# A change to a kernel

A Trainium2 kernel in Tile. Each change is traced through the code before it is run; then its result is given, and at the end why.

## The inputs

From the reference program:

~~~python
D_MODEL = 1024
BATCH = 1
SEQ = 1024
DEPTH = 1
DEC_BATCH = 1
DEC_SEQ = 4096
PAST_LEN = 128
HEAD_DIM = 64
N_HEADS = 8
KV_HEADS = 2
GROUP = N_HEADS // KV_HEADS
D_ATTN = N_HEADS * HEAD_DIM
D_KV = KV_HEADS * HEAD_DIM
D_CONV = D_MODEL // 2
CONV_GROUPS = 8
D_MIX = D_ATTN + D_CONV
WINDOW = 128
BLOCK = 128
KEY_SPAN = BLOCK + 2 * WINDOW
CONV_K = 31
CONV_PAD = (CONV_K - 1) // 2
PROJ_WIDTH = D_ATTN + 2 * D_KV + D_ATTN + 2 * D_CONV + D_CONV
SPLITS = (D_ATTN, D_ATTN + D_KV, D_ATTN + 2 * D_KV, 2 * D_ATTN + 2 * D_KV,
          2 * D_ATTN + 2 * D_KV + 2 * D_CONV)
EPS = 1e-6
NEG = -1e30
kernel_name = "hymba_swa_conformer_encoder"
_drawn_inputs = setup_inputs
def setup_inputs(seed: int = 0) -> dict:
    key = jax.random.key(seed)
    ks = jax.random.split(key, 12)
    f32 = jnp.float32
    x_prompt = jax.random.normal(ks[0], (BATCH, SEQ, D_MODEL), f32)
    x_sample = jax.random.normal(ks[1], (DEC_BATCH, DEC_SEQ, D_MODEL), f32)
    norm_g = 1.0 + 0.02 * jax.random.normal(ks[2], (DEPTH, D_MODEL), f32)
    w_in = jax.random.normal(ks[3], (DEPTH, D_MODEL, PROJ_WIDTH), f32) * D_MODEL ** -0.5
    attn_sink = 0.5 * jax.random.normal(ks[4], (DEPTH, N_HEADS), f32)
    dw_w = jax.random.normal(ks[5], (DEPTH, CONV_K, D_CONV), f32) * CONV_K ** -0.5
    dw_b = 0.02 * jax.random.normal(ks[6], (DEPTH, D_CONV), f32)
    conv_ln_g = 1.0 + 0.02 * jax.random.normal(ks[7], (DEPTH, D_CONV), f32)
    conv_ln_b = 0.02 * jax.random.normal(ks[8], (DEPTH, D_CONV), f32)
    w_out = jax.random.normal(ks[9], (DEPTH, D_MIX, D_MODEL), f32) * D_MIX ** -0.5
    final_g = 1.0 + 0.02 * jax.random.normal(ks[10], (D_MODEL,), f32)
    return {"x_prompt": x_prompt, "x_sample": x_sample, "norm_g": norm_g, "w_in": w_in,
            "attn_sink": attn_sink, "dw_w": dw_w, "dw_b": dw_b, "conv_ln_g": conv_ln_g,
            "conv_ln_b": conv_ln_b, "w_out": w_out, "final_g": final_g}
def setup_inputs(seed=0):
    import zlib
    import numpy as np
    out = dict(_drawn_inputs(seed))
    spreads = {}
    factors = {'norm_g': 6.787,
     'attn_sink': 8.0,
     'dw_b': 18.662,
     'conv_ln_g': 34.932,
     'conv_ln_b': 35.617,
     'final_g': 8.497}
    for name, (base, spread) in spreads.items():
        noise = np.random.default_rng([zlib.crc32(name.encode()), seed]).standard_normal(out[name].shape)
        drawn = base * np.exp(spread * noise) if base else spread * noise
        out[name] = __import__('jax').numpy.asarray(drawn.astype(out[name].dtype))
    for name, factor in factors.items():
        out[name] = (out[name] * factor).astype(out[name].dtype)
    return out
~~~

## The kernel

This version passes the check below. Parts that the changes do not touch are left out, as marked.

~~~python
import math
from contextlib import ExitStack
import concourse.bass as bass
import concourse.tile as tile
from concourse import mybir
from concourse._compat import with_exitstack
from concourse.masks import make_identity
F16 = mybir.dt.float16
F32 = mybir.dt.float32
F32R = mybir.dt.float32r
I32 = mybir.dt.int32
AF = mybir.ActivationFunctionType
ALU = mybir.AluOpType
AX = mybir.AxisListType
P = 128
D = 1024
KD = D // P
H = 8
DH = 64
G = 512
NB = G // P
TAPS = 31
SIDE = 4
PAD = 15
HALO = P + PAD
HW = HALO + G + PAD
EPS = 1e-6
XSCALE = 2.0 ** 8
VSCALE = 2.0 ** -17
GAMMA = 2.0 ** 35
PSCALE = 2.0 ** 14
MSCALE = 2.0 ** -45
LNMAX = 23.0
NT_A = 10
NT_B = 12
T_K, T_V, T_Q, T_G = 0, 1, 2, 6
INF = float("inf")
class Buf:
    def __init__(self, tag, make, t=None):
        self.tag, self.make, self.t = tag, make, t
        self.state, self.left, self.last, self.live = {}, 0, 0.0, make is None
class Op:
    __slots__ = ("eng", "cost", "fn", "prio", "seq", "ndep", "succ", "ready", "start", "end", "alloc", "bufs", "add")
class Plan:
    LAT = {"PE": 0.0, "ACT": 90.0, "DVE": 70.0, "POOL": 60.0, "SP": 0.0}
    CROSS = 200.0
    DRAIN = 200.0
    NEAR = 30.0
    def __init__(self, tc):
        self.tc, self.ops, self.seq, self.shift = tc, [], 0, 0.0
        self.free = {e: 0.0 for e in self.LAT}
        self.dma = 0.0
        self.slots, self.queue = {}, {}
    def buf(self, pool, shape, dtype, tag, bufs):
        b = Buf(tag, True)
        n = self.seq
        b.make = lambda: pool.tile(shape, dtype, tag=tag, name=f"{tag}_{n}", bufs=bufs)
        if tag not in self.slots:
            self.slots[tag], self.queue[tag] = [0.0] * bufs, []
        return b
    def hold(self, *bufs):
        for b in bufs:
            b.left += 1
    def drop(self, *bufs):
        for b in bufs:
            b.left -= 1
    def op(self, eng, cost, fn, r=(), w=(), add=False):
        o = Op()
        o.add = add
        self.seq += 1
        o.eng, o.cost, o.fn, o.seq, o.prio = eng, cost, fn, self.seq, self.seq + self.shift
        o.succ, o.ready, o.end, o.start, o.alloc, o.bufs = [], 0.0, None, None, [], []
        deps = set()
        for items, write in ((r, False), (w, True)):
            for it in items:
                b, key = it if isinstance(it, tuple) else (it, None)
                if b.make and not b.state:
                    self.queue[b.tag].append(b)
                for k, (wr, rd) in b.state.items():
                    if key is None or k is None or k == key:
                        if wr is not None:
                            deps.add(wr)
                        if write:
                            deps.update(rd)
                if write:
                    if key is None:
                        b.state = {None: (o, [])}
                    else:
                        b.state[key] = (o, [])
                else:
                    b.state.setdefault(key, (None, []))[1].append(o)
                if b not in o.bufs:
                    o.bufs.append(b)
                    b.left += 1
        deps.discard(o)
        o.ndep = 0
        for d in deps:
            if d.end is None:
                d.succ.append(o)
                o.ndep += 1
            else:
                o.ready = max(o.ready, self._arrive(d, o))
        self.ops.append(o)
        return o
    def _arrive(self, d, o):
        if d.eng == o.eng:
            return d.end + self.LAT[d.eng]
        return d.end + self.CROSS + (self.DRAIN if d.eng == "PE" else 0.0)
    def _avail(self, o):
        t, taken = o.ready, {}
        for b in o.bufs:
            if b.live:
                continue
            s, n = self.slots[b.tag], taken.get(b.tag, 0)
            if len(s) <= n or self.queue[b.tag][n] is not b:
                return INF
            t = max(t, sorted(s)[n])
            taken[b.tag] = n + 1
        return t
    def flush(self):
        cand = {e: [o for o in self.ops if o.eng == e and o.ndep == 0] for e in self.free}
        left, order = len(self.ops), []
        while left:
            best = None
            for e, c in cand.items():
                f = self.free[e]
                for o in c:
# ... lines 128 to 130 left out
                    k = (max(s, f + self.NEAR), o.prio)
                    if best is None or k[0] < best[0][0] or (k[0] == best[0][0] and e == best[2].eng and k[1] < best[0][1]):
                        best = (k, s, o)
            if best is None:
# ... lines 135 to 139 left out
            if o.add:
                self.free["POOL"] = s + 1200.0
                self.dma = max(self.dma, s + 1500.0) + o.cost
                o.end = self.dma + 3000.0
            elif o.eng == "SP":
                self.free["SP"] = s + 60.0
                self.dma = max(self.dma, s + 1200.0) + o.cost
                o.end = self.dma + 1700.0
            else:
                self.free[o.eng] = o.end = s + o.cost
            for b in o.bufs:
                if not b.live:
                    b.live = True
                    o.alloc.append(b)
                    self.slots[b.tag].remove(min(self.slots[b.tag]))
                    self.queue[b.tag].pop(0)
            for b in o.bufs:
                b.left -= 1
                b.last = max(b.last, o.end)
                if b.left == 0 and b.tag in self.slots:
                    self.slots[b.tag].append(b.last + self.CROSS)
            for n in o.succ:
                n.ndep -= 1
                n.ready = max(n.ready, self._arrive(o, n))
                if n.ndep == 0:
                    cand[n.eng].append(n)
            order.append(o)
        with self.tc.manual_schedule():
            for o in sorted(order, key=lambda o: (o.start, o.seq)):
                for b in o.alloc:
                    b.t = b.make()
                o.fn()
        self.ops = []
def c_act(n, aps=0):
    return 93.0 + 0.834 * n + 93.0 * min(aps, 1) + 50.0 * max(aps - 1, 0)
def c_dve(n, aps=0):
    return 69.0 + n / 0.96 + 61.0 * aps
def c_dve2(n, aps=0):
    return 69.0 + n / 1.92 + 61.0 * aps
@with_exitstack
def hymba_kernel(ctx, tc, x_p, x_s, w_in, norm_g, sink, dw_w, vecs, w_out, final_g, dist, y_p, y_s):
    nc = tc.nc
    V, S, T, GP = nc.vector, nc.scalar, nc.tensor, nc.gpsimd
    PSUM = bass.MemoryType.PSUM
    pl = Plan(tc)
    seqs = [(x_p, y_p, x_p.shape[0]), (x_s, y_s, x_s.shape[0])]
    groups = []
    for si, (_, _, L) in enumerate(seqs):
        for g in range(L // G):
            groups.append((si, g, L // G))
    NG = len(groups)
    def pool(stack, name, side="left", space=None):
        kw = {} if space is None else {"space": space}
        return stack.enter_context(tc.tile_pool(name=name, bufs=1, side=side, reuse_waits="tile", **kw))
    cst = pool(ctx, "cst")
    dram = ctx.enter_context(tc.tile_pool(name="dram", bufs=1, space=bass.MemoryType.DRAM))
    psq = pool(ctx, "psq", space=PSUM)
    def perm(shape, dtype, name):
        return Buf(None, None, cst.tile(shape, dtype, name=name))
    def dbuf(shape, dtype, tag):
        return Buf(None, None, dram.tile(shape, dtype, tag=tag, name=tag))
    def dma(dst, src, nbytes, r, w):
        pl.op("SP", nbytes / 326.0, lambda: nc.sync.dma_start(dst(), src()), r=r, w=w)
    def dma_add(dst, src, nbytes, r, w):
        pl.op("POOL", nbytes / 180.0, lambda: nc.gpsimd.dma_start(dst(), src(), accum_op=ALU.add), r=r, w=w, add=True)
    def dma_t(dst, src, nbytes, r, w):
        pl.op("SP", nbytes / 177.0, lambda: nc.sync.dma_start(dst(), src(), transpose=True), r=r, w=w)
    ident = cst.tile([P, P], F32, name="ident")
    make_identity(nc, ident)
    ones = cst.tile([1, P], F32, name="ones")
    V.memset(ones, 1.0)
    ng = perm([P, KD], F32, "ng")
    vec_b = perm([P, 3, 4], F32, "vec_sb")
    taps_b = perm([P, 4, TAPS], F32, "taps")
# ... lines 214 to 216 left out
    sink_b = perm([P, H], F32, "sink_sb")
    rsc_b = perm([P, KD], F32, "rsc")
    wmx_b = perm([P, KD], F32, "wmx")
    gsc_b = perm([P, 4], F32, "gsc")
    inv_b = perm([P, 1], F32, "inv")
# ... lines 222 to 228 left out
    def small(pl_pool, n, tag, bufs=4, dt=F32, p=P):
        return pl.buf(pl_pool, [p, n], dt, tag, bufs)
# ... lines 231 to 234 left out
        cur, view = yi, (lambda b: b.t.bitcast(F32))
# ... lines 236 to 238 left out
            def step(cur=cur, view=view, a=a, b=b, y=y):
                pl.op(eng, cost + 80, lambda: en.tensor_scalar(a.t, view(cur), view(cur), v.t, ALU.mult, ALU.mult), [cur, v], [a])
                pl.op(eng, cost - 20, lambda: en.tensor_scalar(b.t, a.t, -0.5, 1.5, ALU.mult, ALU.add), [a], [b])
                pl.op(eng, cost, lambda: en.tensor_scalar(y.t, view(cur), b.t, None, ALU.mult), [cur, b], [y])
            step()
            cur, view = y, (lambda b: b.t)
    def rsqrt_neg(sp, dst, v, eng):
# ... lines 246 to 248 left out
        cur, view = yi, (lambda b: b.t.bitcast(F32))
        for it, c in enumerate((-3.0, -12.0, -768.0)):
            a = small(sp, 1, "rn_a", 2)
            y = dst if it == 2 else small(sp, 1, "rn_y", 2)
            def step(cur=cur, view=view, a=a, y=y, c=c):
                pl.op(eng, cost, lambda: en.tensor_scalar(a.t, view(cur), view(cur), v.t, ALU.mult, ALU.mult), [cur, v], [a])
                pl.op(eng, cost, lambda: en.tensor_scalar(y.t, a.t, c, view(cur), ALU.add, ALU.mult), [cur, a], [y])
            step()
            cur, view = y, (lambda b: b.t)
    def load_w(c, early):
        if early:
            tag = ("pe", "sg", "pe", "sg", "pe", "qst", "pe", "qst", "pe", "qst")[c]
            w = pl.buf(pat, [P, KD, P], F32, tag, {"pe": 3, "sg": 2, "qst": 2}[tag])
        else:
            w = pl.buf(pxA, [P, KD, P], F32, "xb", 2)
        dma(lambda: w.t, lambda: w_in[c], 524288, [x16[0]] if 8 <= c < NT_A else [], [w])
        if c in (3, 5, 6, 7):
            def by_k():
                for k in range(KD):
                    S.activation(w.t[:, k], w.t[:, k], AF.Copy, scale=ng.t[:, k : k + 1])
            pl.op("ACT", 2340, by_k, [ng, w], [w])
            return w
        en, cost = (V, 1200) if c < T_G else (GP, 2100)
        pl.op("DVE" if c < T_G else "POOL", cost, lambda: en.tensor_tensor(w.t, w.t, ng.t[:, :, None].to_broadcast([P, KD, P]), ALU.mult), [ng, w], [w])
        return w
    def scale_w(c, ws, early):
        n = len(ws)
        mx = small(smx, 4, "w_mx", 2)
        for i, w in enumerate(ws):
            pl.op("DVE", 1140, lambda w=w, i=i: V.tensor_reduce(mx.t[:, i : i + 1], w.t, AX.XY, ALU.max, apply_absolute_value=True), [w], [(mx, i)])
        if n > 1:
            mr = small(smx, 1, "w_mr", 1)
            pl.op("DVE", 105, lambda: V.tensor_reduce(mr.t, mx.t[:, :n], AX.X, ALU.max), [mx], [mr])
        else:
            mr = mx
        ptag, pn = "s", 3
        pt = pl.buf(psA, [P, 4, P], F32, ptag, pn)
        pl.op("PE", 110, lambda: T.transpose(pt.t[0:1, 0, :], mr.t[:, 0:1], ident), [mr], [pt])
        m1, e2 = small(smx, 1, "w_m1", 2, p=1), small(smx, 2, "w_e2", 2, p=1)
        def power():
            V.tensor_reduce(m1.t, pt.t[0:1, 0, :], AX.X, ALU.max)
            V.tensor_scalar(m1.t, m1.t, 1e-12 if c in (T_K, T_Q) else 1e-30, None, ALU.max)
            V.tensor_scalar(e2.t[:, 0:1].bitcast(I32), m1.t.bitcast(I32), 0x7F800000, None, ALU.bitwise_and)
            V.tensor_scalar(e2.t[:, 1:2].bitcast(I32), e2.t[:, 0:1].bitcast(I32), 0x7F800000, None, ALU.bitwise_xor)
        pl.op("DVE", 760, power, [pt], [m1, e2])
        pb = pl.buf(psA, [P, 4, P], F32, ptag, pn)
        pl.op("PE", 230, lambda: T.matmul(pb.t[:, 0, 0:2], ones, e2.t, start=True, stop=True), [e2], [pb])
        sg = small(smx, 1, "w_sg", 2)
        def scales():
            V.tensor_scalar(sg.t, pb.t[:, 0, 1:2], 2.0 ** 12, None, ALU.mult)
            V.tensor_scalar(ucol[:, c : c + 1], pb.t[:, 0, 0:1], 2.0 ** -13 / XSCALE, None, ALU.mult)
            if c >= T_G:
                V.tensor_scalar(ucolh[:, c : c + 1], pb.t[:, 0, 0:1], 2.0 ** -14 / XSCALE, None, ALU.mult)
        pl.op("DVE", 280, scales, [pb], [sg, (ucol_b, c), (ucolh_b, c)])
        return sg
    def split_early(c, w, sg):
        w16 = pl.buf(wtsA, [P, 2, KD, P], F16, f"wA{c}", 1)
        pl.op("ACT", c_act(1024, 1), lambda: S.activation(w16.t[:, 0], w.t, AF.Copy, scale=sg.t), [w, sg], [w16])
        pl.op("DVE", c_dve(1024, 1), lambda: V.scalar_tensor_tensor(w16.t[:, 1], w.t, sg.t, w16.t[:, 0], ALU.mult, ALU.subtract), [w, sg, w16], [w16])
        return w16
    def split_late(c):
        w = load_w(c, False)
        sg = scale_w(c, [w], False)
        w16 = pl.buf(pxA, [P, 2, KD, P], F16, "xt", 2)
        pl.op("ACT", c_act(1024, 1), lambda: S.activation(w.t, w.t, AF.Copy, scale=sg.t), [w, sg], [w])
        pl.op("ACT", c_act(1024), lambda: S.activation(w16.t[:, 0], w.t, AF.Copy), [w], [w16])
        pl.op("POOL", 2200, lambda: GP.tensor_tensor(w16.t[:, 1], w.t, w16.t[:, 0], ALU.subtract), [w, w16], [w16])
        wd = dbuf([P, 2 * KD * P], F16, f"wd{c}")
        dma(lambda: wd.t, lambda: w16.t.rearrange("p a k c -> p (a k c)"), 524288, [w16], [wd])
        return wd
    def row_scales():
        ga, ba, pw = small(smx, 4, "rs_ga", 1), small(smx, 4, "rs_ba", 1), small(smx, 4, "rs_pw", 1)
        c = NT_A + 8
        rsc, gsc = rsc_b.t, gsc_b.t
        pl.op("DVE", 105, lambda: V.scalar_tensor_tensor(ga.t, vec_sb[:, 1], -1.0, vec_sb[:, 1], ALU.mult, ALU.max), [vec_b], [ga])
        pl.op("DVE", 105, lambda: V.scalar_tensor_tensor(ba.t, vec_sb[:, 2], -1.0, vec_sb[:, 2], ALU.mult, ALU.max), [vec_b], [ba])
        pl.op("DVE", 105, lambda: V.scalar_tensor_tensor(ga.t, ga.t, LNMAX, ba.t, ALU.mult, ALU.add), [ga, ba], [ga])
        pl.op("DVE", 105, lambda: V.tensor_tensor(ga.t, ga.t, ucol[:, c : c + 4], ALU.mult), [ga] + [(ucol_b, c + i) for i in range(4)], [ga])
        pl.op("DVE", 105, lambda: V.tensor_scalar(ga.t, ga.t, 2.0 ** 31, 1e-30, ALU.mult, ALU.max), [ga], [ga])
        pl.op("DVE", 105, lambda: V.tensor_scalar(pw.t.bitcast(I32), ga.t.bitcast(I32), 0x7F800000, None, ALU.bitwise_and), [ga], [pw])
        pl.op("DVE", 105, lambda: V.tensor_scalar(gsc.bitcast(I32), pw.t.bitcast(I32), 0x7F800000, None, ALU.bitwise_xor), [pw], [gsc_b])
        pl.op("DVE", 105, lambda: V.tensor_scalar(gsc, gsc, 2.0 ** 13, None, ALU.mult), [gsc_b], [gsc_b])
        pl.op("DVE", 105, lambda: V.tensor_scalar(rsc[:, 4:8], pw.t, 2.0 ** -14, None, ALU.mult), [pw], [(rsc_b, 1)])
        pl.op("DVE", 105, lambda: V.tensor_scalar(rsc[:, 0:4], ucolh[:, T_G : T_G + 4], ucol[:, T_V : T_V + 1], 1.0 / (VSCALE * PSCALE * MSCALE), ALU.mult, ALU.mult), [(ucolh_b, T_G + i) for i in range(4)] + [(ucol_b, T_V)], [(rsc_b, 0)])
    def max_wout(k):
        w = pl.buf(pxA, [P, D], F32, "xb", 2)
        dma(lambda: w.t, lambda: w_out[:, k, :], 524288, [], [w])
        pl.op("DVE", 1130, lambda: V.tensor_reduce(wmx_b.t[:, k : k + 1], w.t, AX.X, ALU.max, apply_absolute_value=True), [w], [(wmx_b, k)])
    def scale_wout():
        mr = small(smx, 1, "w_mr", 1)
        pl.op("DVE", 105, lambda: V.tensor_tensor(wmx_b.t, wmx_b.t, rsc_b.t, ALU.mult), [wmx_b, rsc_b], [wmx_b])
        pl.op("DVE", 105, lambda: V.tensor_reduce(mr.t, wmx_b.t, AX.X, ALU.max), [wmx_b], [mr])
        pt, pb = (pl.buf(psA, [P, 4, P], F32, "s", 3) for _ in range(2))
        pl.op("PE", 110, lambda: T.transpose(pt.t[0:1, 0, :], mr.t[:, 0:1], ident), [mr], [pt])
        m1, e2 = small(smx, 1, "w_m1", 2, p=1), small(smx, 2, "w_e2", 2, p=1)
        pl.op("DVE", 210, lambda: V.tensor_reduce(m1.t, pt.t[0:1, 0, :], AX.X, ALU.max), [pt], [m1])
        pl.op("DVE", 105, lambda: V.tensor_scalar(m1.t, m1.t, 1e-30, None, ALU.max), [m1], [m1])
        pl.op("DVE", 105, lambda: V.tensor_scalar(e2.t[:, 0:1].bitcast(I32), m1.t.bitcast(I32), 0x7F800000, None, ALU.bitwise_and), [m1], [e2])
        pl.op("DVE", 105, lambda: V.tensor_scalar(e2.t[:, 1:2].bitcast(I32), e2.t[:, 0:1].bitcast(I32), 0x7F800000, None, ALU.bitwise_xor), [e2], [e2])
        pl.op("PE", 230, lambda: T.matmul(pb.t[:, 0, 0:2], ones, e2.t, start=True, stop=True), [e2], [pb])
        sg = small(smx, 1, "w_sg", 2)
        pl.op("DVE", 105, lambda: V.tensor_scalar(sg.t, pb.t[:, 0, 1:2], 2.0 ** 13, None, ALU.mult), [pb], [sg])
        pl.op("DVE", 105, lambda: V.tensor_scalar(inv_b.t, pb.t[:, 0, 0:1], 2.0 ** -14, None, ALU.mult), [pb], [inv_b])
        pl.op("DVE", 105, lambda: V.tensor_scalar(rsc_b.t, rsc_b.t, sg.t, None, ALU.mult), [rsc_b, sg], [rsc_b])
    def split_wout(k, after):
        w = pl.buf(pxA, [P, D], F32, "xb", 2)
        dma(lambda: w.t, lambda: w_out[:, k, :], 524288, [after], [w])
        sc = lambda: rsc_b.t[:, k : k + 1]
        pl.op("ACT", c_act(1024, 1), lambda: S.activation(wo.t[:, k, 0], w.t, AF.Copy, scale=sc()), [w, rsc_b], [(wo, k)])
        pl.op("DVE", c_dve(1024, 1), lambda: V.scalar_tensor_tensor(wo.t[:, k, 1], w.t, sc(), wo.t[:, k, 0], ALU.mult, ALU.subtract), [w, rsc_b, (wo, k)], [(wo, k)])
    def inproj(w16, x16):
        ps = pl.buf(psq, [P, G], F32, "mm", 4)
        for k in range(KD):
            def mm(k=k):
                for i, (a, b) in enumerate(((0, 0), (0, 1), (1, 0))):
                    T.matmul(ps.t, w16.t[:, a, k, :], x16.t[:, b, k, :], start=(k == 0 and i == 0), stop=(k == KD - 1 and i == 2))
            pl.op("PE", 648, mm, [w16, x16], [ps])
        return ps
    xscr, mscr = {}, {}
    dist_b = Buf(None, None, pat.tile([P, 2, 3 * P], F32, name="dist_sb"))
    def new_x16(gi):
        return pl.buf(pxA, [P, 2, KD, G], F16, "x16", 2)
    def prep_x(gi, x16, b, after=()):
        si, g, _ = groups[gi]
        src = seqs[si][0]
        row = (g * NB + b) * P
        xb = pl.buf(pxA, [P, D], F32, "xb", 2)
        dma(lambda: xb.t, lambda: src[row : row + P, :], 524288, list(after), [xb])
        xt = pl.buf(pxA, [P, 2, D], F16, "xt", 2)
        ms, v, rs = small(smx, 1, "ms", 2), small(smx, 1, "msv", 2), small(smx, 1, "xrs", 2)
        pl.op("ACT", c_act(1024) + 100, lambda: S.activation(xt.t[:, 1], xb.t, AF.Square, scale=1.0 / math.sqrt(D), accum_out=ms.t), [xb], [(xt, 1), ms])
        pl.op("POOL", 250, lambda: GP.tensor_scalar(v.t, ms.t, EPS, XSCALE ** -2, ALU.add, ALU.mult), [ms], [v])
        rsqrt(smx, rs, v, "x")
        split_x(x16, b, xb, xt, rs, lambda: rs.t)
        if b == NB - 1:
            store_x(gi, x16)
    def split_x(x16, b, xb, xt, rs, rv):
        pl.op("ACT", c_act(1024, 1), lambda: S.activation(xt.t[:, 0], xb.t, AF.Copy, scale=rv()), [xb, rs], [(xt, 0)])
        pl.op("DVE", c_dve(1024, 1), lambda: V.scalar_tensor_tensor(xt.t[:, 1], xb.t, rv(), xt.t[:, 0], ALU.mult, ALU.subtract), [xb, rs, (xt, 0)], [(xt, 1)])
        dma_t(lambda: x16.t[:, :, :, b * P : (b + 1) * P].rearrange("p a k t -> p (a k) t"), lambda: xt.t.rearrange("p a c -> p (a c)"), 524288, [xt], [(x16, b)])
    def store_x(gi, x16):
        xd = dbuf([P, 2 * KD * G], F16, f"xd{gi}")
        dma(lambda: xd.t, lambda: x16.t.rearrange("p a k t -> p (a k t)"), 2097152, [x16], [xd])
        xscr[gi] = xd
    def load_first(b):
        xb = pl.buf(pxA, [P, D], F32, "xb", 2) if b < 2 else pl.buf(pat, [P, D], F32, "kst", 2)
        dma(lambda: xb.t, lambda: seqs[0][0][b * P : (b + 1) * P, :], 524288, [], [xb])
        return xb
    def square_first(xbs):
        ms = [small(smx, 2, "ms4", 2) for _ in range(NB // 2)]
        for b, xb in enumerate(xbs):
            sq = pl.buf(pxA, [P, 2, D], F16, "xt", 2)
            m = ms[b // 2]
            pl.op("ACT", c_act(1024) + 190, lambda b=b, xb=xb, sq=sq, m=m: S.activation(sq.t[:, 1], xb.t, AF.Square, scale=1.0 / math.sqrt(D), accum_out=m.t[:, b % 2 : b % 2 + 1]), [xb], [sq, (m, b % 2)])
        return ms
    def prep_first(x16, xbs):
        for i, ms in enumerate(square_first(xbs)):
            v, a, rs = (small(smx, 2, t, 2) for t in ("v4", "a4", "rs4"))
            y = small(smx, 2, "y4", 2, I32)
            def chain(ms=ms, v=v, a=a, rs=rs, y=y):
                V.tensor_scalar(v.t, ms.t, EPS, XSCALE ** -2, ALU.add, ALU.mult)
                V.tensor_scalar(y.t, v.t.bitcast(I32), -0.5, 1597463007.0, ALU.mult, ALU.add)
                z = y.t.bitcast(F32)
                for it in range(3):
                    V.tensor_tensor(a.t, z, z, ALU.mult)
                    V.scalar_tensor_tensor(a.t, a.t, -0.5, v.t, ALU.mult, ALU.mult)
                    V.scalar_tensor_tensor(rs.t, a.t, 1.5, z, ALU.add, ALU.mult)
                    z = rs.t
            pl.op("DVE", 1900, chain, [ms], [v, a, rs, y])
            for b in (2 * i, 2 * i + 1):
                first_block(x16, b, xbs[b], rs, b % 2)
        store_x(0, x16)
    def first_block(x16, b, xb, rs, c):
# ... lines 422 to 425 left out
        for hf in range(2):
            def half(hf=hf):
                pt = pl.buf(psq, [P, G], F32, "mm", 4)
                pv = lambda: pt.t.rearrange("p (k t) -> p k t", k=4)
                dst = lambda a: x16.t[:, a, 4 * hf : 4 * hf + 4, b * P : (b + 1) * P]
                def tr():
                    for k in range(4):
                        T.transpose(pv()[:, k, :], xb.t[:, (4 * hf + k) * P : (4 * hf + k + 1) * P], ident)
                pl.op("PE", 900, tr, [xb], [pt])
                pl.op("ACT", c_act(512), lambda: S.activation(dst(0), pv(), AF.Copy), [pt], [(x16, (b, hf, 0))])
                pl.op("DVE", c_dve(512), lambda: V.tensor_tensor(dst(1), pv(), dst(0), ALU.subtract), [pt, (x16, (b, hf, 0))], [(x16, (b, hf, 1))])
            half()
    def new_group(gi):
        return {
            "k": pl.buf(pat, [P, 4, 2 * P + G], F16, "kst", 2),
            "v": pl.buf(pat, [P, NB, 2, 2, DH], F16, "vst", 3),
            "q": pl.buf(pat, [P, H, G], F16, "qst", 2),
            "sg": pl.buf(pat, [P, 4, G], F32, "sg", 2),
        }
    lo_half, hi_half = slice(0, 64), slice(64, 128)
    def group_proj(gi, x16, own, prev, t):
        si, g, _ = groups[gi]
        kst, vst, qst, sg = own["k"], own["v"], own["q"], own["sg"]
        ps = inproj(wA[t], x16)
        if t == T_K:
            if g > 0:
                pk = prev["k"]
                pl.op("ACT", c_act(1024), lambda: S.activation(kst.t[:, :, 0 : 2 * P], pk.t[:, :, G : G + 2 * P], AF.Copy), [pk], [(kst, "halo")])
            for kv in range(2):
                def one(kv=kv):
                    r, o = (lo_half, hi_half) if kv == 0 else (hi_half, lo_half)
                    hi = lambda: kst.t[:, 2 * kv, 2 * P :]
                    lo = lambda: kst.t[:, 2 * kv + 1, 2 * P :]
                    pl.op("ACT", 600, lambda: S.activation(hi()[r], ps.t[r], AF.Copy, scale=VSCALE), [ps], [(kst, (kv, 0))])
                    pl.op("ACT", 600, lambda: S.activation(hi()[o], ps.t[r], AF.Copy, scale=VSCALE), [ps], [(kst, (kv, 1))])
                    pl.op("DVE", 712, lambda: V.scalar_tensor_tensor(lo()[r], ps.t[r], VSCALE, hi()[r], ALU.mult, ALU.subtract), [ps, (kst, (kv, 0))], [(kst, (kv, 2))])
                    pl.op("DVE", 712, lambda: V.scalar_tensor_tensor(lo()[o], ps.t[r], VSCALE, hi()[r], ALU.mult, ALU.subtract), [ps, (kst, (kv, 0))], [(kst, (kv, 3))])
                one()
        elif t == T_V:
            vt = pl.buf(pat, [P, G], F32, "vt", 1)
            pl.op("ACT", c_act(512), lambda: S.activation(vt.t, ps.t, AF.Copy, scale=VSCALE), [ps], [vt])
            pt = pl.buf(psA, [P, 4, P], F32, "s", 3)
            def tr():
                for b in range(NB):
                    T.transpose(pt.t[:, b, :], vt.t[:, b * P : (b + 1) * P], ident)
            pl.op("PE", 440, tr, [vt], [pt])
            pv = lambda: pt.t.rearrange("p b (k d) -> p b k d", k=2)
            pl.op("ACT", c_act(512), lambda: S.activation(vst.t[:, :, 0], pv(), AF.Copy), [pt], [(vst, 0)])
            pl.op("DVE", c_dve(512), lambda: V.tensor_tensor(vst.t[:, :, 1], pv(), vst.t[:, :, 0], ALU.subtract), [pt, (vst, 0)], [(vst, 1)])
        elif t < T_G:
            for kv in range(2):
                def one(kv=kv):
                    r, o = (lo_half, hi_half) if kv == 0 else (hi_half, lo_half)
                    h = t - T_Q + 4 * kv
                    qc = VSCALE * 2.0 ** (h % 4 - 3)
                    pl.op("ACT", 600, lambda: S.activation(qst.t[r, h, :], ps.t[r], AF.Copy, scale=qc), [ps], [(qst, (h, 0))])
                    pl.op("DVE", 715, lambda: V.scalar_tensor_tensor(qst.t[o, h, :], ps.t[r], qc, qst.t[r, h, :], ALU.mult, ALU.subtract), [ps, (qst, (h, 0))], [(qst, (h, 1))])
                one()
        else:
            j = t - T_G
            pl.op("ACT", c_act(512, 1), lambda: S.activation(sg.t[:, j, :], ps.t, AF.Tanh, scale=ucolh[:, t : t + 1]), [ps, (ucolh_b, t)], [(sg, j)])
            pl.op("DVE", c_dve(512), lambda: V.scalar_tensor_tensor(sg.t[:, j, :], sg.t[:, j, :], 1.0, ps.t, ALU.add, ALU.mult), [(sg, j), ps], [(sg, j)])
    def attention(gi, qb, cur, prev):
        si, g, n_g = groups[gi]
        ab = g * NB + qb
        last = n_g * NB - 1
        owner = cur if qb >= 0 else prev
        qcols = slice((qb % NB) * P, (qb % NB + 1) * P)
        kbs = [j for j in (-1, 0, 1) if 0 <= ab + j <= last]
        n = len(kbs) * P
        kc0 = (qb + kbs[0]) * P + 2 * P
# ... lines 497 to 499 left out
        for kv in range(2):
            def one(kv=kv):
# ... lines 502 to 506 left out
                for hh in range(4):
                    def score(hh=hh):
                        h = kv * 4 + hh
                        s = pl.buf(psA, [P, 4, P], F32, "s", 3)
                        sv = lambda: s.t.rearrange("p a b -> p (a b)")[:, :n]
                        def mm():
                            q = qst.t[:, h, qcols]
                            T.matmul(sv(), q, kst.t[:, 2 * kv, kc0 : kc0 + n], start=True, stop=False)
                            T.matmul(sv(), q, kst.t[:, 2 * kv + 1, kc0 : kc0 + n], start=False, stop=True)
                        pl.op("PE", n * 0.85, mm, [(qst, (h, 0)), (qst, (h, 1)), kst], [s])
                        pl.op("DVE", 198 + n / 0.96, lambda: V.tensor_tensor_reduce(
                            sc_(hh), sv(), dist_b.t[:, kv, d0 : d0 + n], gcol[:, hh : hh + 1],
                            sink_sb[:, h : h + 1], ALU.add, ALU.min, nm.t[:, hh : hh + 1],
                        ), [s, dist_b, sink_b, gcol_b], [(pe, hh + 2), (nm, hh)])
                    score()
# ... lines 522 to 526 left out
                def norm():
                    V.tensor_tensor(den.t, den.t, es.t, ALU.add)
                    V.reciprocal(rc.t, den.t)
                    V.tensor_scalar(rc.t, rc.t, PSCALE, None, ALU.mult)
# ... lines 531 to 536 left out
                dma_t(lambda: pT.t[:, : 8 * nk, :], lambda: flat().bitcast(F16)[:, : 8 * n], 2048 * n, [(pe, hh) for hh in range(4)], [pT])
                pTs.append(pT)
            one()
        nk = len(kbs)
        o = pl.buf(psA, [P, 4, P], F32, "o", 1)
        for i, kb in enumerate(kbs):
            vb = qb + kb
            vst = (cur if vb >= 0 else prev)["v"]
            for m, (a, lo) in enumerate(((0, 0), (0, 1), (1, 0))):
                def pv(i=i, vb=vb, vst=vst, m=m, a=a, lo=lo):
                    def mm():
                        for kv, r in enumerate((lo_half, hi_half)):
                            mov = pTs[kv].t[:, : 8 * nk, :].rearrange("p (h a i) t -> p h a i t", a=2, h=4)[:, :, a, i, :]
                            T.matmul(o.t[r], vst.t[:, vb % NB, lo, kv, :], mov, start=(i == 0 and m == 0), stop=(i == nk - 1 and m == 2))
                    pl.op("PE", 216 + 95 * (i == 0 and m == 0) + 204 * (i == len(kbs) - 1 and m == 2), mm, pTs + [vst], [o])
                pv()
        t2, mx = pl.buf(pat, [P, 4, P], F32, "t2", 1), pl.buf(pat, [P, 2, 4, P], F16, "mx", 1)
        sg = owner["sg"]
        pl.op("DVE", c_dve(512), lambda: V.tensor_tensor(t2.t, o.t, sg.t[:, :, qcols], ALU.mult), [o, sg], [t2])
        pl.op("ACT", c_act(512), lambda: S.activation(mx.t[:, 0], t2.t, AF.Copy, scale=MSCALE), [t2], [(mx, 0)])
        pl.op("DVE", c_dve(512, 1), lambda: V.scalar_tensor_tensor(mx.t[:, 1], t2.t, MSCALE, mx.t[:, 0], ALU.mult, ALU.subtract), [t2, (mx, 0)], [(mx, 1)])
        md = dbuf([P, 1024], F16, f"md{si}_{ab}")
        dma(lambda: md.t, lambda: mx.t.rearrange("p a j t -> p (a j t)"), 262144, [mx], [md])
        mscr[si, ab] = md
    smA = pool(st_a, "smA", side="right")
    wA, wd = {}, {}
    x16 = {0: new_x16(0)}
    own = {0: new_group(0)}
    dma(lambda: ng.t, lambda: norm_g, 4096, [], [ng])
    xbs = [load_first(0)]
    w_k = load_w(T_K, True)
    xbs += [load_first(b) for b in range(1, NB)]
    prep_first(x16[0], xbs)
    def first_weights(cs, ws=None):
        ws = ws or [load_w(c, True) for c in cs]
        sg = scale_w(cs[0], ws, True)
        for c, w in zip(cs, ws):
            wA[c] = split_early(c, w, sg)
    first_weights([T_K], [w_k])
    first_weights([T_V])
    dma(lambda: sink_sb, lambda: sink, 4096, [], [sink_b])
    pl.op("DVE", 105, lambda: V.tensor_scalar(sink_sb, sink_sb, -1.0, None, ALU.mult), [sink_b], [sink_b])
    dma(lambda: dist_b.t[:, 0], lambda: dist, 196608, [], [dist_b])
    dma(lambda: vec_sb, lambda: vecs, 6144, [], [vec_b])
    dma(lambda: taps, lambda: dw_w, 63488, [], [taps_b])
    first_weights([T_G])
    first_weights([T_G + 1])
    first_weights([2, 3, 4, 5])
    uq, uk = ucol[:, T_Q : T_Q + 1], ucol[:, T_K : T_K + 1]
    ig = [small(smx, 1, f"ig{kv}", 1) for kv in range(2)]
    for hh in range(4):
        pl.op("DVE", 105, lambda hh=hh: V.tensor_scalar(gcol[:, hh : hh + 1], uq, uk, -GAMMA * 2.0 ** -(hh + 1), ALU.mult, ALU.mult), [(ucol_b, T_Q), (ucol_b, T_K)], [(gcol_b, hh)])
    pl.op("DVE", 125, lambda: V.reciprocal(ig[0].t, gcol[:, 3:4]), [(gcol_b, 3)], [ig[0]])
    for kv in (1, 0):
        pl.op("DVE", 105, lambda kv=kv: V.tensor_scalar(ig[kv].t, ig[0].t, -(2.0 ** -(4 + 4 * kv)), None, ALU.mult), [ig[0]], [ig[kv]])
        pl.op("DVE", c_dve(384, 1), lambda kv=kv: V.tensor_scalar(dist_b.t[:, kv], dist_b.t[:, 0], ig[kv].t, -1e38, ALU.mult, ALU.max), [dist_b, ig[kv]], [dist_b])
    x16[1] = new_x16(1)
# ... lines 594 to 599 left out
    def slot(gi, blocks, i, qb):
        nb = len(blocks)
        attention(gi, qb, own[gi], own.get(gi - 1))
        if gi + 2 < NG:
            for b in range(NB if i == 0 else 0):
                prep_x(gi + 2, x16[gi + 2], b)
        if gi + 1 < NG:
            for t in range(i * NT_A // nb, (i + 1) * NT_A // nb):
                group_proj(gi + 1, x16[gi + 1], own[gi + 1], own[gi], t)
    def blocks_of(gi):
        _, g, n_g = groups[gi]
        return list(range(-1 if g > 0 else 0, NB if g == n_g - 1 else NB - 1))
    for gi in range(NG - 1):
        if gi + 1 < NG:
            own[gi + 1] = new_group(gi + 1)
        if gi + 2 < NG:
            x16[gi + 2] = new_x16(gi + 2)
        blocks = blocks_of(gi)
        for i, qb in enumerate(blocks):
            slot(gi, blocks, i, qb)
            if gi < 6 and i in (1, 2):
                c = 2 * gi + i - 1
                wd[c] = split_late(NT_A + c)
        if gi >= 6:
            if gi == 6:
                row_scales()
            for k in range(4 * (gi - 6), min(KD, 4 * (gi - 6) + 4)):
                max_wout(k)
            if gi == 7:
                scale_wout()
    wB = []
    for c in range(NT_B):
        def load(c=c):
            t = pl.buf(wtsA, [P, 2, KD, P], F16, f"wA{c}", 1) if c < NT_A else pl.buf(pxA, [P, 2, KD, P], F16, "xt", 2)
            dma(lambda: t.t.rearrange("p a k c -> p (a k c)"), lambda: wd[c].t, 524288, [wd[c]], [t])
            wB.append(t)
        load()
    def start_b(gi, prev):
        si, g, n_g = groups[gi]
        x16 = new_x16(gi)
        xd = xscr[gi]
        dma(lambda: x16.t.rearrange("p a k t -> p (a k t)"), lambda: xd.t, 2097152, [xd], [x16])
        h = pl.buf(pxA, [P, 4, HW], F32, "h", 1) if gi % 2 == 0 else pl.buf(B["pb"], [P, 4, HW], F32, "h1", 1)
        if g == 0:
            pl.op("POOL", 300, lambda: GP.memset(h.t[:, :, 0:HALO], 0.0), [], [(h, "a")])
        else:
            ph = prev["h"]
            pl.op("ACT", c_act(572), lambda: S.activation(h.t[:, :, 0:HALO], ph.t[:, :, G : G + HALO], AF.Copy), [ph], [(h, "a")])
        if g == n_g - 1:
            pl.op("POOL", 100, lambda: GP.memset(h.t[:, :, HALO + G :], 0.0), [], [(h, "b")])
        return {"h": h, "x": x16, "gi": gi}
    def glu(cur, j):
        h = cur["h"]
        pv = inproj(wB[2 * j], cur["x"])
        pg = inproj(wB[2 * j + 1], cur["x"])
        th = lambda: h.t[:, j, HALO : HALO + G]
        cg = NT_A + 2 * j + 1
        pl.op("ACT", c_act(512, 1), lambda: S.activation(th(), pg.t, AF.Tanh, scale=ucolh[:, cg : cg + 1]), [pg, (ucolh_b, cg)], [(h, j)])
        pl.op("DVE", c_dve(512), lambda: V.scalar_tensor_tensor(th(), th(), 1.0, pv.t, ALU.add, ALU.mult), [pv, (h, j)], [(h, j)])
    def conv_gate(cur, j):
        ps = inproj(wB[8 + j], cur["x"])
        i = cur["gi"] % 2
        c = NT_A + 8 + j
        pl.op("ACT", c_act(512, 1), lambda: S.activation(sgc.t[:, i, j, :], ps.t, AF.Silu, scale=ucol[:, c : c + 1]), [ps, (ucol_b, c)], [(sgc, (i, j))])
        pl.op("ACT", c_act(512, 1), lambda: S.activation(sgc.t[:, i, j, :], sgc.t[:, i, j, :], AF.Copy, scale=gsc_b.t[:, j : j + 1]), [(sgc, (i, j)), gsc_b], [(sgc, (i, j))])
    for j in range(4):
        def tap(j=j, c=NT_A + 2 * j):
            pl.op("DVE", 100, lambda: V.tensor_scalar(taps[:, j, :], taps[:, j, :], ucolh[:, c : c + 1], None, ALU.mult), [taps_b, (ucolh_b, c)], [(taps_b, j)])
        tap()
    for qb in blocks_of(NG - 1):
        attention(NG - 1, qb, own[NG - 1], own[NG - 2])
    B = {}
    curs = {0: start_b(0, None)}
    sgc = pl.buf(pxA, [P, 2, 4, G], F32, "x16", 2)
    for j in range(4):
        glu(curs[0], j)
    for j in range(4):
        conv_gate(curs[0], j)
    pl.hold(sgc, *wB, curs[0]["h"])
    pl.flush()
    pl.drop(*wB, curs[0]["h"])
    st_a.close()
    pb, smB = pool(ctx, "pb", side="right"), pool(ctx, "smB", side="right")
    B["pb"] = pb
    psB = pool(ctx, "psB", side="right", space=PSUM)
    fg = Buf(None, None, pb.tile([P, D], F32, name="fg"))
    wo = Buf(None, None, pb.tile([P, KD, 2, D], F16, name="wo"))
    def load_out(after):
        for k in range(KD):
            split_wout(k, after)
        dma(lambda: fg.t, lambda: final_g, 524288, [after], [fg])
        pl.op("ACT", c_act(1024), lambda: S.activation(fg.t, fg.t, AF.Copy, scale=-(2.0 ** -13)), [fg], [fg])
    def gates(cur):
        cur["gates"] = True
        for j in range(4):
            conv_gate(cur, j)
    def spare(i, shape, dtype):
        return pl.buf(wtsA, shape, dtype, f"wA{i}", 1)
    def conv_chunk(b0, nb, cur, extra=None):
# ... lines 699 to 705 left out
        for pair in ((0, 1), (2, 3)):
            pa, side = None, SIDE if n > P and cur["gi"] else 0
            for i in range(side):
                pp = pl.buf(pb, [P, 2, G], F32, "pp" if i else "pa", 2)
                for j in pair:
                    def prod(j=j, i=i, pp=pp):
                        k = TAPS - 1 - i
                        w = taps[:, j, k : k + 1]
                        src = lambda: h.t[:, j, o0 + k : o0 + k + n]
                        hr = [(h, j), (h, "a"), (h, "b"), (taps_b, j)]
                        if i == 0:
                            pl.op("ACT", c_act(n, 2), lambda: S.activation(pp.t[:, j % 2, :n], src(), AF.Identity, scale=w, bias=vec_sb[:, 0, j : j + 1]), hr + [vec_b], [(pp, j)])
                        else:
                            pl.op("ACT", c_act(n, 1), lambda: S.activation(pp.t[:, j % 2, :n], src(), AF.Copy, scale=w), hr, [(pp, j)])
# ... lines 720 to 724 left out
            for k in range(TAPS - side):
                for j in pair:
                    def tap(j=j, k=k, pa=pa):
                        a = acc[j]
                        w = taps[:, j, k : k + 1]
                        src = lambda: h.t[:, j, o0 + k : o0 + k + n]
                        hr = [(h, j), (h, "a"), (h, "b")]
                        if k == 0 and pa:
                            pl.op("DVE", c_dve(n, 1), lambda: V.scalar_tensor_tensor(a.t[:, :n], src(), w, pa.t[:, j % 2, :n], ALU.mult, ALU.add), hr + [(taps_b, j), pa], [a])
                        elif k == 0:
                            pl.op("DVE", c_dve2(n, 2), lambda: V.tensor_scalar(a.t[:, :n], src(), w, vec_sb[:, 0, j : j + 1], ALU.mult, ALU.add), hr + [(taps_b, j), vec_b], [a])
                        else:
                            pl.op("DVE", c_dve(n, 1), lambda: V.scalar_tensor_tensor(a.t[:, :n], src(), w, a.t[:, :n], ALU.mult, ALU.add), hr + [a], [a])
                    tap()
        return acc
    def ln_batch(acc, nb):
        cs, mv = [], small(smB, 2 * NB, "mv", 2)
        for i in range(nb):
            c = pl.buf(psB, [P, 4, P], F32, "c", 4)
            def tr(c=c, i=i):
                for j in range(4):
                    T.transpose(c.t[:, j, :], acc[j].t[:, i * P : (i + 1) * P], ident)
            pl.op("PE", 440, tr, acc, [c])
            st = small(smB, 6, "bst", 2)
            pl.op("DVE", c_dve(512), lambda c=c, st=st: V.bn_stats(st.t, c.t.rearrange("p j t -> p (j t)")), [c], [st])
            pl.op("DVE", 85, lambda i=i, st=st: V.bn_aggr(mv.t[:, 2 * i : 2 * i + 2], st.t), [st], [(mv, i)])
            cs.append(c)
        mean = lambda: mv.t.rearrange("p (i s) -> p i s", s=2)[:, :nb, 0]
        var = lambda: mv.t.rearrange("p (i s) -> p i s", s=2)[:, :nb, 1]
        v, rs, nmr, a = (small(smB, NB, t, 2) for t in ("lv", "lrs", "nmr", "la"))
        y = small(smB, NB, "ly0", 2, I32)
        def chain():
            c = slice(0, nb)
            V.tensor_scalar(v.t[:, c], var(), EPS, None, ALU.add)
            V.tensor_scalar(y.t[:, c], v.t[:, c].bitcast(I32), -0.5, 1597463007.0, ALU.mult, ALU.add)
            z = y.t[:, c].bitcast(F32)
            for it in range(3):
                V.tensor_tensor(a.t[:, c], z, z, ALU.mult)
                V.scalar_tensor_tensor(a.t[:, c], a.t[:, c], -0.5, v.t[:, c], ALU.mult, ALU.mult)
                V.scalar_tensor_tensor(rs.t[:, c], a.t[:, c], 1.5, z, ALU.add, ALU.mult)
                z = rs.t[:, c]
            V.scalar_tensor_tensor(nmr.t[:, c], mean(), -1.0, z, ALU.mult, ALU.mult)
        pl.op("DVE", 1900, chain, [mv], [v, y, a, rs, nmr])
        return cs, rs, nmr
    def ln_norm(st, i):
        cs, rs, nmr = st
        xn = pl.buf(pb, [P, 4, P], F32, "xn", 2)
        pl.op("ACT", 790, lambda: S.activation(xn.t, cs[i].t, AF.Identity, bias=nmr.t[:, i : i + 1], scale=rs.t[:, i : i + 1]), [cs[i], nmr, rs], [xn])
        return xn
    def ln_act(qb, xn, cur, prev):
        own_g = (cur if qb >= 0 else prev)["gi"] % 2
        bk = pl.buf(psB, [P, 4, P], F32, "c", 4)
        def tr():
            for j in range(4):
                T.transpose(bk.t[:, j, :], xn.t[:, j, :], ident)
# ... lines 780 to 783 left out
            def act(j=j):
                pl.op("ACT", c_act(128, 2), lambda: S.activation(z.t[:, j, :], bk.t[:, j, :], AF.Silu, bias=vec_sb[:, 2, j : j + 1], scale=vec_sb[:, 1, j : j + 1]), [bk, vec_b], [(z, j)])
# ... lines 786 to 790 left out
    def out_mm(po, m, k0):
        for k in range(k0, k0 + 4):
            for a, b in ((0, 0), (0, 1), (1, 0)):
                def mm(k=k, a=a, b=b):
                    for hf in range(2):
                        T.matmul(
                            po[hf].t, m.t[:, a, k - k0, :], wo.t[:, k, b, hf * 512 : (hf + 1) * 512],
                            start=(k == 0 and a == 0 and b == 0), stop=(k == KD - 1 and a == 1),
                        )
                pl.op("PE", 432, mm, [(m, a) if k0 else m, (wo, k)], po)
    def out_first(gi, qb):
        si, g, n_g = groups[gi]
        ab = g * NB + qb
        ma = pl.buf(pb, [P, 2, 4, P], F16, "ma", 2)
        md = mscr[si, ab]
        dma(lambda: ma.t.rearrange("p a j t -> p (a j t)"), lambda: md.t, 262144, [md], [ma])
        po = [pl.buf(psq, [P, 512], F32, "mm", 4) for _ in range(2)]
        out_mm(po, ma, 0)
        return po
    def out_second(gi, qb, po, mc, eng="POOL"):
# ... lines 811 to 821 left out
            def half(hf=hf):
                xs = lambda: yb.t[:, hf * 512 : (hf + 1) * 512]
                if late:
                    pl.op("DVE", c_dve(512, 1), lambda: V.scalar_tensor_tensor(xs(), po[hf].t, inv_b.t, xs(), ALU.mult, ALU.add), [po[hf], (yb, hf), inv_b], [(yb, hf)])
                else:
                    pl.op("ACT", c_act(512), lambda: S.activation(xs(), po[hf].t, AF.Copy, scale=inv_b.t), [po[hf], inv_b], [(yb, hf)])
# ... lines 828 to 831 left out
            def square(hf=hf):
                sq = pl.buf(pb, [P, 512], mybir.dt.bfloat16, "sq", 2)
                xs = lambda: yb.t[:, hf * 512 : (hf + 1) * 512]
                pl.op("ACT", c_act(512) + 100, lambda: S.activation(sq.t, xs(), AF.Square, scale=1.0 / math.sqrt(D), accum_out=ms.t[:, hf : hf + 1]), [(yb, hf)], [sq, (ms, hf)])
# ... lines 836 to 838 left out
        if late:
            for hf in range(2):
                def last(c=slice(hf * 512, (hf + 1) * 512), hf=hf):
                    pl.op("DVE", c_dve(512, 1), lambda: V.scalar_tensor_tensor(yb.t[:, c], yb.t[:, c], rs.t, fg.t[:, c], ALU.mult, ALU.mult), [(yb, hf), rs, fg], [(yb, hf)])
                    dma(lambda: dst[ab * P : (ab + 1) * P, c], lambda: yb.t[:, c], 262144, [(yb, hf)], [])
# ... lines 844 to 852 left out
    for gi in range(NG):
        si, g, n_g = groups[gi]
        cur, prev = curs[gi], curs.get(gi - 1)
# ... lines 856 to 882 left out
_ORDER = ["x_p", "x_s", "w_in", "norm_g", "sink", "dw_w", "vecs", "w_out", "final_g", "dist"]
def kernel(**inputs):
# ... lines 885 to 921 left out
    args = [nc.dram_tensor(n, arrays[n].shape, F32, kind="ExternalInput").ap() for n in _ORDER]
    args.append(nc.dram_tensor("y_p", (lp, D), F32, kind="ExternalOutput").ap())
    args.append(nc.dram_tensor("y_s", (ls, D), F32, kind="ExternalOutput").ap())
# ... lines 925 to 930 left out
~~~

## The check

Each version is built for the chip and then run in the instruction-level simulator with its race detector on. The run must end, and the outputs must be finite and agree with the reference within bounds. A version can fail by a data race, a semaphore race, a deadlock, NaN or inf, wrong values, a read of memory that it has not written, or a refusal by the build. The simulator fills memory that was never written with NaN and refuses most reads of bytes that still belong to an earlier tile. Tile gives a tile its slot at its first write; tiles of one tag take their slots in the order in which the code first writes them, while other ready work may be reordered; a deadlock over slots is found when the kernel is built.

## Change 1, to the kernel above

~~~diff
--- before.py
+++ after.py
@@ -271,7 +271,7 @@
         en, cost = (V, 1200) if c < T_G else (GP, 2100)
         pl.op("DVE" if c < T_G else "POOL", cost, lambda: en.tensor_tensor(w.t, w.t, ng.t[:, :, None].to_broadcast([P, KD, P]), ALU.mult), [ng, w], [w])
         return w
-    def scale_w(c, ws, early):
+    def absmax_w(c, ws):
         n = len(ws)
         mx = small(smx, 4, "w_mx", 2)
         for i, w in enumerate(ws):
@@ -281,6 +281,8 @@
             pl.op("DVE", 105, lambda: V.tensor_reduce(mr.t, mx.t[:, :n], AX.X, ALU.max), [mx], [mr])
         else:
             mr = mx
+        return mr
+    def scale_w(c, mr):
         ptag, pn = "s", 3
         pt = pl.buf(psA, [P, 4, P], F32, ptag, pn)
         pl.op("PE", 110, lambda: T.transpose(pt.t[0:1, 0, :], mr.t[:, 0:1], ident), [mr], [pt])
@@ -306,9 +308,11 @@
         pl.op("ACT", c_act(1024, 1), lambda: S.activation(w16.t[:, 0], w.t, AF.Copy, scale=sg.t), [w, sg], [w16])
         pl.op("DVE", c_dve(1024, 1), lambda: V.scalar_tensor_tensor(w16.t[:, 1], w.t, sg.t, w16.t[:, 0], ALU.mult, ALU.subtract), [w, sg, w16], [w16])
         return w16
-    def split_late(c):
+    def load_late(c):
         w = load_w(c, False)
-        sg = scale_w(c, [w], False)
+        return w, absmax_w(c, [w])
+    def split_late(c, w, mr):
+        sg = scale_w(c, mr)
         w16 = pl.buf(pxA, [P, 2, KD, P], F16, "xt", 2)
         pl.op("ACT", c_act(1024, 1), lambda: S.activation(w.t, w.t, AF.Copy, scale=sg.t), [w, sg], [w])
         pl.op("ACT", c_act(1024), lambda: S.activation(w16.t[:, 0], w.t, AF.Copy), [w], [w16])
@@ -356,13 +360,13 @@
         sc = lambda: rsc_b.t[:, k : k + 1]
         pl.op("ACT", c_act(1024, 1), lambda: S.activation(wo.t[:, k, 0], w.t, AF.Copy, scale=sc()), [w, rsc_b], [(wo, k)])
         pl.op("DVE", c_dve(1024, 1), lambda: V.scalar_tensor_tensor(wo.t[:, k, 1], w.t, sc(), wo.t[:, k, 0], ALU.mult, ALU.subtract), [w, rsc_b, (wo, k)], [(wo, k)])
-    def inproj(w16, x16):
+    def inproj(w16, x16, pieces=False):
         ps = pl.buf(psq, [P, G], F32, "mm", 4)
         for k in range(KD):
             def mm(k=k):
                 for i, (a, b) in enumerate(((0, 0), (0, 1), (1, 0))):
                     T.matmul(ps.t, w16.t[:, a, k, :], x16.t[:, b, k, :], start=(k == 0 and i == 0), stop=(k == KD - 1 and i == 2))
-            pl.op("PE", 648, mm, [w16, x16], [ps])
+            pl.op("PE", 648, mm, [w16] + ([(x16, ("k", k // 2, a)) for a in range(2)] if pieces else [x16]), [ps])
         return ps
     xscr, mscr = {}, {}
     dist_b = Buf(None, None, pat.tile([P, 2, 3 * P], F32, name="dist_sb"))
@@ -569,7 +573,7 @@
     prep_first(x16[0], xbs)
     def first_weights(cs, ws=None):
         ws = ws or [load_w(c, True) for c in cs]
-        sg = scale_w(cs[0], ws, True)
+        sg = scale_w(cs[0], absmax_w(cs[0], ws))
         for c, w in zip(cs, ws):
             wA[c] = split_early(c, w, sg)
     first_weights([T_K], [w_k])
@@ -616,16 +620,19 @@
             x16[gi + 2] = new_x16(gi + 2)
         blocks = blocks_of(gi)
         for i, qb in enumerate(blocks):
+            if gi < 6 and i == 1:
+                first = load_late(NT_A + 2 * gi)
             slot(gi, blocks, i, qb)
-            if gi < 6 and i in (1, 2):
-                c = 2 * gi + i - 1
-                wd[c] = split_late(NT_A + c)
-        if gi >= 6:
-            if gi == 6:
+            if gi < 6 and i == 1:
+                wd[2 * gi] = split_late(NT_A + 2 * gi, *first)
+                second = load_late(NT_A + 2 * gi + 1)
+            if gi < 6 and i == 2:
+                wd[2 * gi + 1] = split_late(NT_A + 2 * gi + 1, *second)
+            if gi in (6, 7) and i in (1, 2):
+                for k in range(2):
+                    max_wout(4 * (gi - 6) + 2 * (i - 1) + k)
+            if gi == 7 and i == 3:
                 row_scales()
-            for k in range(4 * (gi - 6), min(KD, 4 * (gi - 6) + 4)):
-                max_wout(k)
-            if gi == 7:
                 scale_wout()
     wB = []
     for c in range(NT_B):
@@ -638,7 +645,12 @@
         si, g, n_g = groups[gi]
         x16 = new_x16(gi)
         xd = xscr[gi]
-        dma(lambda: x16.t.rearrange("p a k t -> p (a k t)"), lambda: xd.t, 2097152, [xd], [x16])
+        xv = lambda: xd.t.rearrange("p (a k t) -> p a k t", a=2, k=KD)
+        for i in range(4):
+            def piece(ks=slice(2 * i, 2 * i + 2), i=i):
+                for a in range(2):
+                    dma(lambda: x16.t[:, a, ks], lambda: xv()[:, a, ks], 262144, [xd], [(x16, ("k", i, a))])
+            piece()
         h = pl.buf(pxA, [P, 4, HW], F32, "h", 1) if gi % 2 == 0 else pl.buf(B["pb"], [P, 4, HW], F32, "h1", 1)
         if g == 0:
             pl.op("POOL", 300, lambda: GP.memset(h.t[:, :, 0:HALO], 0.0), [], [(h, "a")])
@@ -650,14 +662,14 @@
         return {"h": h, "x": x16, "gi": gi}
     def glu(cur, j):
         h = cur["h"]
-        pv = inproj(wB[2 * j], cur["x"])
-        pg = inproj(wB[2 * j + 1], cur["x"])
+        pv = inproj(wB[2 * j], cur["x"], True)
+        pg = inproj(wB[2 * j + 1], cur["x"], True)
         th = lambda: h.t[:, j, HALO : HALO + G]
         cg = NT_A + 2 * j + 1
         pl.op("ACT", c_act(512, 1), lambda: S.activation(th(), pg.t, AF.Tanh, scale=ucolh[:, cg : cg + 1]), [pg, (ucolh_b, cg)], [(h, j)])
         pl.op("DVE", c_dve(512), lambda: V.scalar_tensor_tensor(th(), th(), 1.0, pv.t, ALU.add, ALU.mult), [pv, (h, j)], [(h, j)])
     def conv_gate(cur, j):
-        ps = inproj(wB[8 + j], cur["x"])
+        ps = inproj(wB[8 + j], cur["x"], True)
         i = cur["gi"] % 2
         c = NT_A + 8 + j
         pl.op("ACT", c_act(512, 1), lambda: S.activation(sgc.t[:, i, j, :], ps.t, AF.Silu, scale=ucol[:, c : c + 1]), [ps, (ucol_b, c)], [(sgc, (i, j))])
~~~

### Trace

1. The diff, hunk by hunk.
- `scale_w(c, ws, early)` is cut in two. `absmax_w(c, ws)` makes `w_mx` (2 slots) and `w_mr` (1 slot) and returns `mr`. `scale_w(c, mr)` keeps the PSUM tag `s`, `w_m1`, `w_e2`, `w_sg`, `ucol` and `ucolh`.
- `split_late` is cut into `load_late` (tag `xb`, `w_mx`) and `split_late(c, w, mr)` (tag `xt`, DRAM `wd{c}`).
- `inproj` gains `pieces`, which changes the declared reads of `x16` to keys `("k", k // 2, a)`.
- `first_weights` calls the two halves in a row.
- In the group loop, the late loads move ahead, `max_wout` goes into slots i = 1, 2 of groups 6 and 7, and `row_scales` and `scale_wout` go to group 7, i = 3.
- `start_b` turns one 2 MiB DMA into 8 DMAs of 262144 bytes, in `piece`, onto `x16` (tag `x16`, 2 slots).
- `glu` and `conv_gate` pass `True` to `inproj`.

2. The split of `scale_w`. With one weight, `mr = mx`, shape [128, 4], and the transpose reads `mr.t[:, 0:1]`, which the reduction for i = 0 writes. With four weights, `mr` is the reduced [128, 1] tile. `scale_w` no longer uses `ws`, `n` or `mx`, and `c` is still a parameter for `power` and `scales`. Both printed callers match the new signatures. Every name resolves.

3. Does holding `w` across a slot block tag `xb`? `self.queue[b.tag].append(b)` happens at a buffer's first op. In group 0, the order in `xb` is four blocks of `prep_x` (i = 0), then weight 10 (before slot 1), then weight 11 (after slot 1). The printed `slot` runs `prep_x` only for i == 0, so nothing in slot 1 asks for `xb` behind weight 10. Weight 10 holds one of two slots until its two activations and the subtraction in `split_late`. These need `xt`, whose earlier users are the `sq` tiles of `square_first` and the `prep_x` blocks, already ahead in the queue, and `s`, whose earlier users are the `scale_w` calls of `first_weights`, attention scores and the transpose of the V projection. Of those, the V projection of group 1 needs x16[1], filled from earlier `xb` tiles. No cycle shows in the printed operations.

4. Does `w_mx` run out, or do two loads mix? `first` is consumed by `split_late` before `second = load_late(...)` is called. At i = 2, `second` is consumed. Groups 0 and 2 have blocks 0, 1, 2, so i = 2 exists there; group 1 has five blocks; groups 3 to 5 have four. Indices `wd[2 * gi]` and `wd[2 * gi + 1]` run 0..11 with weights 10..21. `range(NT_B)` reads exactly 0..11.

5. The moved `w_out` maxima. Group 6: i = 1 gives k = 0, 1 and i = 2 gives 2, 3. Group 7: i = 1 gives 4, 5 and i = 2 gives 6, 7. All eight columns of `wmx_b` are recorded before `scale_wout`. Group 7 is (1, 5, 8), so `blocks_of` gives -1, 0, 1, 2 and i = 3 occurs. `row_scales` reads `ucol` columns 18..21, written by group 5, and writes both halves of `rsc_b` before `scale_wout` reads them. `gsc_b` is ready before `conv_gate`. This part holds together.

6. Do the piece keys in the plan match? Writes are declared on `("k", i, a)` for i = 0..3, a = 0, 1. Reads for k = 0, 1 name i = 0; k = 4 names i = 2; k = 7 names i = 3. The test `k == key` compares equal tuples, so each matmul operation waits in the plan for the two pieces of its k. By declaration, all eight pieces are covered.

7. Are the bytes of each piece what its declaration says? The code is:
`def piece(ks=slice(2 * i, 2 * i + 2), i=i):`
`for a in range(2):`
`dma(lambda: x16.t[:, a, ks], lambda: xv()[:, a, ks], 262144, [xd], [(x16, ("k", i, a))])`
The slice and `i` are bound as defaults at definition, so each piece keeps its own pair of k. The name `a` is a local of `piece`, and the two lambdas close over it as a variable. When are they called? `dma` only records `lambda: nc.sync.dma_start(dst(), src())` in `pl.op`, which appends the operation. The body is called by `o.fn()` in `flush`, after `b.t = b.make()`; `b.t` is None before. So `dst()` and `src()` run long after `piece()` has returned, when its `a` is 1.

8. Piece by piece.
- Piece 0: the operation keyed `("k", 0, 0)` issues `x16.t[:, 1, 0:2]` from `xv()[:, 1, 0:2]`; the one keyed `("k", 0, 1)` issues the same.
- Piece 2: both issue `[:, 1, 4:6]`.
- Piece 3: both issue `[:, 1, 6:8]`.
Per partition the tile is 2 × 8 × 512 × 2 = 16384 bytes. The pieces cover bytes 8192 to 16383 twice and bytes 0 to 8191 never. The eager tuple `(x16, ("k", i, a))` hides this from the plan, since it takes a = 0 and then 1.

9. Does another operation fill half 0? In the second phase `start_b` makes a fresh tile by `new_x16(gi)`, and its only printed writes are these DMAs. The high half was stored by `store_x` into `xd`, but only the second half comes back from it. The source view shape [128, 2, 512] agrees with the destination, so no shape error stops it sooner.

10. Who reads half 0? `inproj` runs `T.matmul(ps.t, w16.t[:, a, k, :], x16.t[:, b, k, :], ...)` for (a, b) = (0, 0), (0, 1), (1, 0). The very first matmul, k = 0, reads `x16.t[:, 0, 0, :]`. It is called from `glu(curs[0], 0)`. The slot in tag `x16` was used by tiles of the first phase, such as x16[8] or x16[9], so its bytes 0..8191 still belong to that earlier tile. The read is refused as another tile's data; nothing of the new tile was written there.

11. Could something else be met sooner? The doubled DMAs write the same bytes with no order in the plan's declarations. The Trainium skill's page on DMA says two DMAs through the same engine are not ordered without a completion semaphore, but Tile draws its dependencies from the actual access patterns, so this write-after-write gets its wait. The operands stay legal: an fp16 view with a contiguous last dimension, DRAM to SBUF. The tile size is unchanged.

12. Weighing. The split of the weight scaling and the moved maxima close. The late-bound `a` leaves the high half of every reloaded `x16` unwritten on every schedule, and the first `glu` matmul reads it. NaN or stale values would be the consequence if the read went on, but the read itself comes first. The forecast is a read of memory still holding another tile's data.

Verdict before the run: it reads memory that it has not written, or goes out of bounds (chance of passing: 3 in 100).

### Result

The version read memory that it had not written, or went out of bounds.

~~~text
RuntimeError: Attempt to read data for sbuf tensor x16_4499_7800 (id: 1220) accessed memory that's potentially conflicting with
  - x16_2931_6143 (line 57, id: 974)
~~~

## Why change 1 failed

Another version passed the same check. Against the failing version (the hunks that bear on the fault; 3 others are left out):

~~~diff
--- before.py
+++ after.py
@@ -645,12 +645,7 @@
         si, g, n_g = groups[gi]
         x16 = new_x16(gi)
         xd = xscr[gi]
-        xv = lambda: xd.t.rearrange("p (a k t) -> p a k t", a=2, k=KD)
-        for i in range(4):
-            def piece(ks=slice(2 * i, 2 * i + 2), i=i):
-                for a in range(2):
-                    dma(lambda: x16.t[:, a, ks], lambda: xv()[:, a, ks], 262144, [xd], [(x16, ("k", i, a))])
-            piece()
+        dma(lambda: x16.t.rearrange("p a k t -> p (a k t)"), lambda: xd.t, 2097152, [xd], [x16])
         h = pl.buf(pxA, [P, 4, HW], F32, "h", 1) if gi % 2 == 0 else pl.buf(B["pb"], [P, 4, HW], F32, "h1", 1)
         if g == 0:
             pl.op("POOL", 300, lambda: GP.memset(h.t[:, :, 0:HALO], 0.0), [], [(h, "a")])
~~~

In `piece()`, `lambda: x16.t[:, a, ks]` and `lambda: xv()[:, a, ks]` close over the loop variable `a`. `dma` only records an operation; `flush` calls `o.fn()` after `piece()` has returned, when `a` is 1. The key `("k", i, a)` was evaluated at once, so the plan counts both halves as written. All 8 DMAs fill half 1: bytes 8192 to 16383 of each partition twice, bytes 0 to 8191 never. `inproj` then reads `x16.t[:, b, k, :]` with b = 0. Those bytes belong to an earlier tile of tag `x16`, which the message names as `x16_2931_6143`. The message does not name the reading instruction; likely it is a matmul of `glu(curs[0], 0)`.

The deciding rule is Python's late binding, from the code; the refusal of foreign bytes is the checker's rule, shown by the message. The repair is the single DMA of 2097152 bytes onto the whole tile, which writes both halves: a cure, not a silencing. It protected the first kernel too. The 3 other hunks are not printed; since this DMA declares a write of the whole tile, reads declared by piece or by whole tile would both wait for it.

A chip would be harmed (not run): no instruction refills half 0, so the matmuls would use another tile's contents.

The trace in hindsight. The forecast was right, and by the real cause. Steps 7 and 8 decided it: `a` is read when `o.fn()` runs, so both DMAs of each piece take half 1. Step 5 is false where it says "`ucol` columns 18..21, written by group 5": with weights 10 + 2·gi and 11 + 2·gi, group 4 writes 18 and 19, group 5 writes 20 and 21. Its conclusion stands, since both come before group 7. Step 10's "such as x16[8] or x16[9]" was a guess; the message gives only `x16_2931_6143`. Step 3 leaned on left-out lines for the fill of x16[1]. The message settles that the build got past the slots and moved loads; the passing version keeps those edits, which closes steps 2 to 5. No second fault was named.

To carry over. When one DMA is split in a loop whose address lambdas run later, check every loop variable inside them for a default binding. A dependency key evaluated at once can look right while the deferred slices all name the last half.
